# A hybrid decoder stack of RWKV, sparse, memory and cross attention

A Trainium2 kernel in Tile, and a series of changes to it. Each change is traced through the code, then its result is given.

The kernel keeps the residual stream as feature-major pages of 128 partitions by 512 tokens and multiplies them with weights split into high and low float32r parts. `first_block` computes an RWKV branch (`pairs`, `inverse`, `gates`, `chunks`), a sparse attention (`nsa`) and a memory attention, whose results meet in `Y` and pass through `out_proj`; further mixers, cross attention and MLPs follow. The stages are Python generators whose `yield`s mark steps, and the order in which steps are drawn is the program order from which dependencies are derived. Pages come from tagged pools with fixed slot counts (`px`, `wk`, `mp`, `py` and others), and PSUM tiles from the tags `acc`, `psr`, `psc` and `psf`. The framework orders reads and writes of each tile and lets a new tile of a tag wait until an earlier one is released.

## The inputs

The reference program's inputs, by name, type and shape:

~~~text
x: float32 [1, 512, 1024]
mem: float32 [1, 256, 1024]
norm_in_g: float32 [1, 1024]
w_in: float32 [1, 1024, 3596]
rwkv_mu: float32 [1, 2176]
rwkv_w0: float32 [1, 512]
rwkv_w_up: float32 [1, 64, 512]
rwkv_a0: float32 [1, 512]
rwkv_a_up: float32 [1, 64, 512]
rwkv_k_k: float32 [1, 512]
rwkv_k_a: float32 [1, 512]
rwkv_r_k: float32 [1, 8, 64]
rwkv_ln_w: float32 [1, 512]
rwkv_ln_b: float32 [1, 512]
nsa_cmp_pos: float32 [1, 32, 64]
nsa_cmp_k_w1: float32 [1, 2048, 64]
nsa_cmp_k_w2: float32 [1, 64, 64]
nsa_cmp_v_w1: float32 [1, 2048, 64]
nsa_cmp_v_w2: float32 [1, 64, 64]
nsa_gate_b: float32 [1, 12]
nsa_out_g: float32 [1, 256]
mem_norm_g: float32 [1, 1024]
w_mem_kv: float32 [1, 1024, 512]
mem_out_g: float32 [1, 256]
w_out: float32 [1, 1024, 1024]
norm_final_g: float32 [1024]
mem_2: float32 [1, 256, 1024]
ev_norm_2: float32 [1, 1024]
ev_w_in_2: float32 [1, 1024, 1984]
diff_lq1_2: float32 [1, 64]
diff_lk1_2: float32 [1, 64]
diff_lq2_2: float32 [1, 64]
diff_lk2_2: float32 [1, 64]
diff_subln_2: float32 [1, 128]
mla_g_cq_2: float32 [1, 256]
mla_w_uq_2: float32 [1, 256, 768]
mla_g_ckv_2: float32 [1, 128]
mla_w_ukv_2: float32 [1, 128, 1024]
ev_w_out_2: float32 [1, 1024, 1024]
od_norm_2: float32 [1, 1024]
sb_w_in_2: float32 [1, 1024, 3072]
sb_w_out_2: float32 [1, 1024, 1024]
xa_norm_2: float32 [2, 1024]
xa_mem_norm_2: float32 [2, 1024]
xa_wq_2: float32 [2, 1024, 1024]
xa_wkv_2: float32 [2, 1024, 2048]
xa_wo_2: float32 [2, 1024, 1024]
mlp_norm_2: float32 [2, 1024]
mlp_w1_2: float32 [2, 1024, 4096]
mlp_w2_2: float32 [2, 4096, 1024]
final_norm_2: float32 [1024]
~~~

## The kernel

This version passes the check below. Parts that the changes do not touch are left out, as marked.

~~~python
import math
from collections import namedtuple
from contextlib import ExitStack, contextmanager
import numpy as np
import concourse.bass as bass
import concourse.tile as tile
from concourse import mybir
F32 = mybir.dt.float32
F32R = mybir.dt.float32r
BF16 = mybir.dt.bfloat16
AF = mybir.ActivationFunctionType
ALU = mybir.AluOpType
AX = mybir.AxisListType
P = 128
T = 512
D = 1024
NT = 4
KD = 8
CH = 64
NCH = T // CH
MASKED = -float(2.0 ** 100)
EPS = 1e-6
AHEAD = 2
CUT = 12
EARLY, EARLY0 = 30, 30
FF = 4096
_INS = ["x", "mem", "norm_in_g", "w_in", "rwkv_mu", "rwkv_w0", "rwkv_w_up", "rwkv_a0", "rwkv_a_up",
        "rwkv_k_k", "rwkv_k_a", "rwkv_r_k", "rwkv_ln_w", "rwkv_ln_b", "nsa_cmp_pos", "nsa_cmp_k_w1",
        "nsa_cmp_k_w2", "nsa_cmp_v_w1", "nsa_cmp_v_w2", "nsa_gate_b", "nsa_out_g", "mem_norm_g",
        "w_mem_kv", "mem_out_g", "w_out", "norm_final_g", "mem_2", "ev_norm_2", "ev_w_in_2",
        "diff_lq1_2", "diff_lk1_2", "diff_lq2_2", "diff_lk2_2", "diff_subln_2", "mla_g_cq_2",
        "mla_w_uq_2", "mla_g_ckv_2", "mla_w_ukv_2", "ev_w_out_2", "od_norm_2", "sb_w_in_2",
        "sb_w_out_2", "xa_norm_2", "xa_mem_norm_2", "xa_wq_2", "xa_wkv_2", "xa_wo_2", "mlp_norm_2",
        "mlp_w1_2", "mlp_w2_2", "final_norm_2"]
_VECS = [("rwkv_mu", 17), ("rwkv_w0", 4), ("rwkv_a0", 4), ("rwkv_k_k", 4), ("rwkv_k_a", 4),
         ("rwkv_r_k", 4), ("rwkv_ln_w", 4), ("rwkv_ln_b", 4), ("nsa_out_g", 2), ("mem_out_g", 2),
         ("norm_in_g", 8), ("mem_norm_g", 8), ("norm_final_g", 8), ("ev_norm_2", 8), ("od_norm_2", 8),
         ("diff_subln_2", 1), ("mla_g_cq_2", 2), ("mla_g_ckv_2", 1),
         ("xa_norm_2", 16), ("xa_mem_norm_2", 16), ("mlp_norm_2", 16), ("final_norm_2", 8)]
def _tables():
# ... lines 41 to 54 left out
    out["dist"] = np.where((np.arange(T)[None, :] - 3 * P) // CH <= p // CH, -np.abs(p - u) * 8.0,
                           MASKED).astype(np.float32)
    blk = 16 * np.arange(32)[None, None, :] + 31
    tt = (np.arange(NT)[None, :, None] * P + np.arange(P)[:, None, None])
    ok = (blk <= tt) & (np.arange(32)[None, None, :] < 31)
    out["cmpmask"] = ok.reshape(P, NT * 32).astype(np.float32)
    def rope(theta, h):
        inv = (np.float32(theta) ** (-np.arange(h, dtype=np.float32) / np.float32(h))).astype(np.float32)
        ang = (np.arange(T, dtype=np.float32)[:, None] * inv[None, :]).astype(np.float32).astype(np.float64)
        a = np.concatenate([np.cos(ang), np.sin(ang)], 1).astype(np.float32)
        return a.reshape(NT, P, 2 * h).transpose(1, 0, 2).reshape(P, NT * 2 * h)
    out["ropen"] = rope(500000.0, 8)
    out["ropem"] = rope(10000.0, 32)
    return out
def tile_kernel(ctx, tc, a, cst, cols, out, dbg=None):
    nc = tc.nc
    PSUM = bass.MemoryType.PSUM
    V, S, G, PE = nc.vector, nc.scalar, nc.gpsimd, nc.tensor
    NF, NX = (dbg or {}).get("npg", (17, 24))
    def tap(name, ap):
        if dbg is not None and name in dbg:
            nc.gpsimd.dma_start(out=dbg[name], in_=ap)
    const = ctx.enter_context(tc.tile_pool(name="const", bufs=1))
    small = ctx.enter_context(tc.tile_pool(name="small", bufs=4))
    wpool = ctx.enter_context(tc.tile_pool(name="wpool", bufs=2))
    pages = ctx.enter_context(tc.tile_pool(name="pages", bufs=1))
    ps_acc = ctx.enter_context(tc.tile_pool(name="ps_acc", bufs=2, space=PSUM))
    banks = ctx.enter_context(tc.tile_pool(name="banks", bufs=2, space=PSUM))
    def acc_ps():
        return ps_acc.tile([P, 512], F32, name="acc", tag="acc")
    def ps_r():
        return banks.tile([P, 512], F32, name="psr", tag="psr")
    def ps_c():
        return banks.tile([P, 512], F32, name="psc", tag="psc")
    def ps_f():
        return banks.tile([P, 512], F32, name="psf", tag="psf")
    turn = [0]
    def of(*kinds):
        turn[0] += 1
        return kinds[turn[0] % len(kinds)]()
    def ps_x():
        return of(ps_r, ps_c, ps_f)
    def ps_any():
        return of(ps_r, ps_c, ps_f, acc_ps)
    def paged(pool, tag, n):
        return lambda name, dt=F32: pool.tile([P, T], dt, name=name, tag=tag, bufs=n)
    px = paged(pages, "px", 8)
    def pair(name, dt=F32):
        t_ = pages.tile([P, 2, T], dt, name=name, tag="py", bufs=10)
        return t_[:, 0], t_[:, 1]
    role = {}
    def page(kind):
        def new(name, dt=F32):
            return role[kind](name, dt)
        new.__name__ = kind
        return new
    pf, ph, pe, pe1, pet, pot, pss, psq, prb, pcs, pvs, pft, pft1, pyb, pwk, pwt, pyn, pcl, pnk, pmp, pmo = map(
        page, ("pf", "h", "e", "e1", "et", "o", "ss", "sq", "rb", "c", "vs", "ft", "ft1", "yb", "wk", "wt", "yn", "cl", "nk", "mp", "mo"))
    def pgr(name, new):
        return (new(name + "h", F32R), new(name + "l", F32R))
    def ypair(name):
        return pair(name, F32R)
    @contextmanager
    def space(name, side, *kinds, wides=0, mem=0):
        with tc.tile_pool(name=name, bufs=1, side=side, reuse_waits="tile") as pool:
            for *ks, n in kinds:
                for k in ks:
                    role[k] = paged(pool, ks[0], n)
            if wides:
                role["wide"] = lambda name: pool.tile([P, 1024], F32, name=name, tag="wide", bufs=wides)
            if mem:
                role["mem"] = lambda name: pool.tile([P, 256], F32, name=name, bufs=1)
            yield
    def second_pages():
        role.clear()
        ctx.enter_context(space("second", "left", ("pf", NX), ("h", 16), ("e", "e1", 6), ("et", 4), ("o", 4),
                                ("ss", 4), ("sq", 2), ("rb", 2), ("c", 2), mem=1))
    def wide(name):
        return role["wide"](name)
    H = (slice(0, 64), slice(64, 128))
    K = {}
    def load_const(n, new=pf):
        off, w = cols[n]
        K[n] = new("k_" + n)[:, :w] if w > P else small.tile([P, w], F32, name="k_" + n, bufs=1)
        nc.sync.dma_start(out=K[n], in_=cst[:, off:off + w])
        return K[n]
    nvec = sum(n for _, n in _VECS)
    vec = const.tile([P, nvec], F32, name="vec")
    nc.scalar.dma_start(out=vec, in_=a["vecs"])
    off, w = cols["ident"]
    ident = const.tile([P, P], F32, name="ident")
# ... lines 146 to 150 left out
    def vcol(name, j=0):
        return vec[:, VO[name] + j:VO[name] + j + 1]
    ones = const.tile([P, 1], F32, name="ones")
    V.memset(ones, 1.0)
    lam = const.tile([P, 1], F32, name="lam")
    lam_init = 0.8 - 0.6 * math.exp(0.0)
    identb = const.tile([P, P], BF16, name="identb")
    maskb = {n: const.tile([P, P], BF16, name="mb_" + n) for n in ("causal", "strict", "chunk")}
    mhalf = const.tile([P, 64], F32, name="mhalf")
    V.memset(mhalf, -0.5)
    def run(g):
        for _ in g:
            pass
    def split(src, hi, lo, scale=None):
        if scale is None:
            S.copy(hi, src)
            V.tensor_tensor(out=lo, in0=src, in1=hi.bitcast(F32), op=ALU.subtract)
        else:
            S.activation(hi, src, AF.Copy, scale=scale)
            V.scalar_tensor_tensor(out=lo, in0=src, scalar=scale, in1=hi.bitcast(F32), op0=ALU.mult,
                                   op1=ALU.subtract)
    def wsplit(shape, loads):
        raw = wpool.tile(shape, F32, name="wraw", tag="wraw", bufs=2)
        for sel, src in loads:
            nc.sync.dma_start(out=sel(raw), in_=src)
        hi = wpool.tile(shape, F32R, name="whi", tag="whi", bufs=2)
        lo = wpool.tile(shape, F32R, name="wlo", tag="wlo", bufs=2)
        split(raw, hi, lo)
        return hi, lo
    def wunit(W, k0, nk, c0, w):
        rows = lambda k, n, c, w_: W[k * P:(k + n) * P, c:c + w_].rearrange("(k p) c -> p k c", p=P)
        if isinstance(c0, tuple):
            wh = w // len(c0)
            return wsplit([P, nk, w], [(lambda r, i=i: r[:, :, i * wh:(i + 1) * wh], rows(k0, nk, c, wh))
                                       for i, c in enumerate(c0)])
        return wsplit([P, nk, w], [(lambda r: r, rows(k0, nk, c0, w))])
    def proj_T(W, c0, w, X, evac, N=T, k0=0, bank=acc_ps, pre=()):
        nk = len(X)
        if isinstance(c0, tuple):
            parts = [(c0[i:i + 2], 256) for i in range(0, len(c0), 2)]
# ... lines 191 to 193 left out
        for c, cw in parts:
            nm = cw // P
            accs = [bank() for _ in range(nm)]
            for u in range(0, nk, 4):
                hi, lo = pre[u // 4] if pre else wunit(W, k0 + u, 4, c, cw)
                for m in range(nm):
                    for k in range(4):
                        xh, xl = X[u + k]
                        kk = u + k
                        mc = slice(m * P, (m + 1) * P)
                        for i, (l_, r_) in enumerate(((hi, xh), (hi, xl), (lo, xh))):
                            PE.matmul(accs[m][:, :N], l_[:, k, mc], r_[:, :N], start=(kk == 0 and i == 0),
                                      stop=(kk == nk - 1 and i == 2))
                    if u + 4 == nk:
                        evac(m0 + m, accs[m][:, :N])
                    yield
            m0 += nm
    def proj_N(W, c0, w, X, evac, ntok=NT, k0=0, bank=acc_ps):
        nk = len(X)
        for c in range(0, w, 256):
            cw = min(256, w - c)
            units = [wunit(W, k0 + u, 4, c0 + c, cw) for u in range(0, nk, 4)]
            for t in range(ntok):
                acc = bank()
                ts_ = slice(t * P, (t + 1) * P)
                for kk in range(nk):
                    hi, lo = units[kk // 4]
                    xh, xl = X[kk]
                    for i, (l_, r_) in enumerate(((xh, hi), (xh, lo), (xl, hi))):
                        PE.matmul(acc[:, :cw], l_[:, ts_], r_[:, kk % 4, :], start=(kk == 0 and i == 0),
                                  stop=(kk == nk - 1 and i == 2))
                evac(t, c, cw, acc[:, :cw])
                yield
    def proj_wide(W, c0, w, X, evac):
        nk = len(X)
        accs = [bank() for bank in (acc_ps, ps_f) for _ in range(2)]
        for u in range(0, nk, 2):
            hi, lo = wunit(W, u, 2, c0, w)
            for t in range(NT):
                ts_ = slice(t * P, (t + 1) * P)
                for k in range(2):
                    xh, xl = X[u + k]
                    for i, (l_, r_) in enumerate(((xh, hi), (xh, lo), (xl, hi))):
                        PE.matmul(accs[t][:, :w], l_[:, ts_], r_[:, k], start=(u + k == 0 and i == 0),
                                  stop=(u + k == nk - 1 and i == 2))
                if u + 2 == nk:
                    evac(t, 0, w, accs[t][:, :w])
                yield
    def rsqrt(dst, src, scale, eps):
        V.tensor_scalar(dst, src, scale, eps, op0=ALU.mult, op1=ALU.add)
        return G.tensor_tensor(out=dst, in0=dst, in1=mhalf[:, :dst.shape[1]], op=ALU.pow)
    xT = []
    class Norm:
        def __init__(self, gname=None, g0=0, engines=(G,)):
            self.engines = engines
            self.ss = []
            self.gain = vec[:, VO[gname] + g0:VO[gname] + g0 + KD] if gname else None
            self.h = []
# ... lines 252 to 261 left out
        def add(self, j):
            self.square(self.ss, j, xT[j])
            self.part(j)
        def part(self, j):
            self.h.append(pgr("h", ph))
            split(xT[j], self.h[j][0], self.h[j][1], self.gain[:, j:j + 1])
# ... lines 268 to 273 left out
        def natural(self):
            rn = small.tile([P, NT], F32, name="rn", tag="rn", bufs=2)
            rsqrt(rn, self.totals(self.ss), 1.0 / D, EPS)
            return rn
# ... lines 278 to 284 left out
        def finish(self):
            rn = self.natural()
            return rn, self.broadcast(rn)
    class Twice(Norm):
        def __init__(self, first, gname):
            super().__init__(gname, 0, (V,))
            self.first, self.us = first, []
            self.gain = small.tile([P, KD], F32, name="gain2", bufs=1)
            V.tensor_tensor(out=self.gain, in0=vec[:, VO[first]:VO[first] + KD], in1=vec[:, VO[gname]:VO[gname] + KD],
                            op=ALU.mult)
        def part(self, j):
            self.square(self.us, j, xT[j], (G,), vcol(self.first, j))
            super().part(j)
        def finish(self):
            r1 = self.natural()
            r2 = small.tile([P, NT], F32, name="rn2", bufs=1)
# ... lines 301 to 313 left out
        def part(self, j):
            V.tensor_scalar(xT[j], xT[j], vcol("final_norm_2", j), None, op0=ALU.mult)
        def finish(self):
            _, rb = super().finish()
            for j in range(KD):
                (G if j % 4 == 3 else V).tensor_tensor(out=xT[j], in0=xT[j], in1=rb, op=ALU.mult)
                nc.sync.dma_start(out=out[j * P:(j + 1) * P], in_=xT[j])
    def out_proj(W, X, nm):
        def evac(j, ps):
            V.tensor_tensor(out=xT[j], in0=xT[j], in1=ps, op=ALU.add)
            nm.add(j)
        yield from proj_T(W, 0, D, X, evac, bank=ps_any)
    def softmax_map(ps, E, sm, scale=1.0):
        nm = small.tile([P, 1], F32, name="nm", tag="nm")
# ... lines 328 to 331 left out
    def column(name):
        return small.tile([P, 1], F32, name=name, tag=name, bufs=6)
    def times_v(ps, E, n, v, w, eng=None):
        for j in range(n):
            PE.transpose(ps[:, j * P:(j + 1) * P], E[:, j * P:(j + 1) * P], ident)
        ET = pet("ET")
# ... lines 338 to 341 left out
    def heads_rs(sq_of, n, dv, eps, new=psq):
        ss = small.tile([P, n], F32, name="nh_ss", tag="nh_ss" + new.__name__)
# ... lines 344 to 350 left out
        rs = small.tile([P, n], F32, name="nh_rs", tag="nh_rs" + new.__name__)
        rsqrt(rs, ss, 1.0 / dv, eps)
        return rs
    def to_feature(srcs, dst, scale=None, bank=ps_x):
        pt = bank()
        for t in range(NT):
            PE.transpose(pt[:, t * P:(t + 1) * P], srcs[t], ident)
        split(pt, dst[0], dst[1], scale)
    def stack_q(src, dst, scale=None):
        for i in range(2):
            split(src[H[i]], dst[i][H[i]], dst[i][H[1 - i]], scale)
# ... lines 362 to 373 left out
    def whole_v(dst, po, hs, os_):
        S.copy(dst[hs], po[os_])
        V.tensor_tensor(out=dst[hs], in0=po[hs], in1=dst[hs], op=ALU.add)
    def stacked_qk(ps, q, k, lo, t, n, start=True, stop=False):
        ts_ = slice(t * P, (t + 1) * P)
        PE.matmul(ps[:, :n], q[:, ts_], k[:, :n], start=start, stop=False)
        PE.matmul(ps[:, :n], q[:, ts_], lo[:, :n], start=False, stop=stop)
    held = []
    def hold(job):
        held.append(job)
    def release():
        while held:
            held.pop(0)()
    def load_x(each=lambda j: None):
        for j in range(KD):
            t_ = px("xT")
            nc.sync.dma_start(out=t_, in_=a["x"][j * P:(j + 1) * P])
            xT.append(t_)
            each(j)
    def mem_norm(name, gname, g0, res, bank=acc_ps):
# ... lines 394 to 420 left out
        rn = res["rn"] = small.tile([P, 2], F32, name="mrn_" + name, bufs=1)
# ... lines 422 to 428 left out
    def late_constants():
        V.tensor_copy(identb, ident)
        for n in ("causal", "strict", "chunk"):
            off, w = cols[n]
            m = pe("mask")[:, :P]
            nc.sync.dma_start(out=m, in_=cst[:, off:off + w])
            V.tensor_copy(maskb[n], m)
        e = []
        for i in (1, 2):
            lql = pe("lam")
            lq, lk = lql[:, :64], lql[:, 64:128]
            for t_, n in ((lq, f"diff_lq{i}_2"), (lk, f"diff_lk{i}_2")):
                src = a[n]
                nc.sync.dma_start(out=t_, in_=bass.AP(tensor=src.tensor, offset=src.offset, ap=[[0, P], [1, 64]]))
            d_ = small.tile([P, 1], F32, name=f"ld{i}", bufs=1)
            V.scalar_tensor_tensor(out=lq, in0=lq, scalar=1.0, in1=lk, op0=ALU.mult, op1=ALU.mult, accum_out=d_)
            e_ = small.tile([P, 1], F32, name=f"le{i}", bufs=1)
            S.activation(e_, d_, AF.Exp)
            e.append(e_)
        V.tensor_tensor(out=lam, in0=e[0], in1=e[1], op=ALU.subtract)
        V.tensor_scalar(lam, lam, lam_init, None, op0=ALU.add)
    def first_block():
        Y = [None] * KD
        mp, np_, late = {}, {}, []
        with space("first", "left", ("pf", "e", "o", NF - 1), ("vs", 4)), space("yb", "right", ("yb", 4)):
            with space("proj", "right", ("h", 16), ("rb", 1)):
                with space("pu", "left", ("u", 2), wides=1):
                    with space("feat", "left", ("ft", "ss", "sq", 6), ("ft1", 6), ("c", 3)):
                        W, nrm, pre = a["w_in"][0], [], []
                        nm = Norm("norm_in_g", 0, (G, V))
                        def start(j):
                            nm.part(j)
                            if j % 4 == 0:
                                pre.append(wunit(W, j, 4, 2048, 128))
                        load_x(start)
                        h = nm.h
                        def norms():
                            for j in range(KD):
                                nm.square(nm.ss, j, xT[j])
                            nrm.extend(nm.finish())
                        lora = pcs("lora")
                        run(shifted(h, nrm, W, 2048, 128, [lora], [16], norms, pre, ps_f))
                        xT.clear()
                        S.activation(lora[0:64], lora[0:64], AF.Tanh)
                        R = rwkv(h, nrm, W, lora, Y)
                        run(R.pairs())
                    with space("inv", "left", ("lx", 2), wides=3):
                        run(memory_kv(mp))
                        run(R.inverse())
                blk = space("blk", "left", ("wk", 8), ("wt", 2), ("yn", 2), ("cl", 4), ("mp", 4))
                blk.__enter__()
                run(R.gates())
                late_constants()
                run(R.chunks())
                run(nsa_proj(h, nrm, W, np_))
                run(memory_q(h, nrm, W, mp))
            with space("att", "right", ("nk", 4), ("e", 4), ("et", 4), ("mo", 6)):
                ng = nsa(np_, late)
                next(ng)
                run(memory(mp, late))
                run(ng)
                run(late_features(late, Y))
            blk.__exit__(None, None, None)
            load_x()
        second_pages()
        nm = Twice("norm_final_g", "ev_norm_2")
        run(out_proj(a["w_out"][0], Y, nm))
        return nm
    def by_row(dst, rb):
        def evac(m, ps):
            V.tensor_tensor(out=dst[m], in0=ps, in1=rb[:, :ps.shape[1]], op=ALU.mult)
        return evac
    def by_token(dst, rn, eng="a"):
        def evac(t, c, w, ps):
            if eng == "a":
                S.activation(dst(t, c, w), ps, AF.Copy, scale=rn[:, t:t + 1])
            else:
                V.tensor_scalar(dst(t, c, w), ps, rn[:, t:t + 1], None, op0=ALU.mult)
        return evac
    def shifted(h, nrm, W, c0, w, dst, mus, before=None, pre=(), bank=acc_ps):
        def evac(m, ps):
            if before:
                before()
            raw = px("raw")
            V.tensor_tensor(out=raw, in0=ps, in1=nrm[1], op=ALU.mult)
            df = px("df")
            G.tensor_tensor(out=df[:, 1:], in0=raw[:, :T - 1], in1=raw[:, 1:], op=ALU.subtract)
            S.mul(df[:, 0:1], raw[:, 0:1], -1.0)
            V.scalar_tensor_tensor(out=dst[m], in0=df, scalar=vcol("rwkv_mu", mus[m]), in1=raw, op0=ALU.mult,
                                   op1=ALU.add)
        yield from proj_T(W, c0, w, h, evac, bank=bank, pre=pre)
    Rwkv = namedtuple("Rwkv", "pairs inverse gates chunks")
    def rwkv(h, nrm, W, lora, Y):
        NB = 4
# ... lines 523 to 526 left out
        hv = small.tile([P, 4, 4], F32, name="hv", bufs=1)
# ... lines 528 to 536 left out
        rk2 = small.tile([P, 4, 2], F32, name="rk2", bufs=1)
# ... lines 538 to 545 left out
        def quads(out, lhsT, rhs, start=True, stop=True):
            for hs in H:
                PE.matmul(out[hs], lhsT[hs], rhs[hs], start=start, stop=stop)
# ... lines 549 to 551 left out
        def pairs():
            rkv = []
            def project(j):
                rT, kT, vT = px("rT"), px("kT"), pvs("vT")
                yield from shifted(h, nrm, W, (512 + j * P, j * P), 256, [kT, rT], [4 + j, j])
                yield from shifted(h, nrm, W, 1024 + j * P, P, [vT], [8 + j])
                rkv.append((rT, kT, vT))
            def features(j):
                rT, kT, vT = rkv[j]
                bank, new = ((ps_r, pft), (ps_c, pft1))[j % 2]
                pj = slice(j * P, (j + 1) * P)
                pw = bank()
# ... lines 564 to 574 left out
                pcj = small.tile([P, NCH], F32, name=f"pc{j}", bufs=1)
# ... lines 576 to 591 left out
                rn = small.tile([P, 8], F32, name="krn", tag="krn")
# ... lines 593 to 598 left out
                kb, ar = (pages.tile([P, NCH, 2, CH], F32, name=n, tag="py", bufs=10) for n in ("kb", "ar"))
# ... lines 600 to 623 left out
                bon = small.tile([P, 8], F32, name=f"bon{j}", bufs=1)
# ... lines 625 to 628 left out
            for j in range(4):
                if j < 3:
                    run(project(j + 1))
                yield from features(j)
        def gates():
            gt.extend(px("gT") for _ in range(4))
            yield from shifted(h, nrm, W, 1536, 512, gt, [12, 13, 14, 15])
            for j in range(4):
                gate_silu2(gt[j], px)
        St = [None] * 4
        ys = [None] * 4
        Yb = []
        wk = {}
        def inverse():
            Ld = wide("Ld").rearrange("p (i j) -> p i j", j=32)
            V.transpose(out=Ld, in_=Ud)
            Xf = wide("Xd")
            Xd = Xf.rearrange("p (c i) -> p c i", i=32)
            G.memset(Xf, 0.0)
            G.memset(Xf[:, ::33], 1.0)
            yield
            tmp = wide("Xt").rearrange("p (c i) -> p c i", i=32)
            for i in range(31):
                for eng, c0, c1 in ((V, 0, min(i + 1, CUT)), (G, CUT, i + 1)):
                    if c0 < c1:
                        n = (slice(None), slice(c0, c1), slice(i + 1, 32))
                        sh = [P, c1 - c0, 31 - i]
                        eng.tensor_tensor(out=tmp[n], in0=Xd[:, c0:c1, i, None].to_broadcast(sh),
                                          in1=Ld[:, None, i + 1:, i].to_broadcast(sh), op=ALU.mult)
                        eng.tensor_tensor(out=Xd[n], in0=Xd[n], in1=tmp[n], op=ALU.add)
                yield
            Ys = wide("Ys").rearrange("p (i b) -> p i b", b=32)
            V.transpose(out=Ys, in_=Xd.rearrange("p c i -> p i c"))
            Xs = wide("Xs").rearrange("p (c b) -> p c b", b=32)
            V.transpose(out=Xs, in_=Xd)
            for j in range(4):
                bs = slice(8 * j, 8 * j + 8)
                yb = pyb("Yb").rearrange("p (b x i) -> p b x i", x=2, i=32)
                V.tensor_tensor(out=yb, in0=Ys[:, :, bs].rearrange("p i b -> p b i")[:, :, None].to_broadcast(
                    [P, 8, 2, 32]), in1=qm[:, None, :, None].to_broadcast([P, 8, 2, 32]), op=ALU.mult)
                u3 = U12[j // 2][:, 256 * (j % 2):256 * (j % 2) + 256].rearrange("p (b t) -> p b t", t=32)
                pl = (ps_r, ps_c)[j % 2]().rearrange("p (x b t) -> p x b t", x=2, t=32)
                Lx = page("lx")("Lx")[:, :256].rearrange("p (b t) -> p b t", t=32)
                for hh in range(2):
                    q0, q1 = slice(64 * hh, 64 * hh + 32), slice(64 * hh + 32, 64 * hh + 64)
                    for b in range(8):
                        PE.matmul(pl[q1, 0, b], u3[q0, b], Xs[q0, :, 8 * j + b], start=True, stop=True)
                    S.copy(Lx[q1], pl[q1, 0])
                for hh in range(2):
                    q0, q1 = slice(64 * hh, 64 * hh + 32), slice(64 * hh + 32, 64 * hh + 64)
                    for b in range(8):
                        PE.matmul(pl[q0, 1, b], Lx[q1, b], Ys[q1, :, 8 * j + b], start=True, stop=True)
                    S.activation(yb[q0, :, 1], pl[q0, 1], AF.Copy, scale=-1.0)
                Yb.append(yb.rearrange("p b x i -> p b (x i)"))
        order = [(j + i, g) for j in (0, 2) for g in range(2) for i in range(2)]
        def prep(it):
            j, g = order[it]
            bank = ps_r
            cs = range(4 * g, 4 * g + 4)
            two = lambda t_: t_.rearrange("p c s t -> p c (s t)")
            h4 = lambda t_: t_.rearrange("p (h b t) -> p h b t", h=2, t=CH)
            new = (px, pwk, pwk)[it % 3]
            MM, Lk, AL = (h4(t_) for t_ in (new("MM"), new("Lk"), pwt("AL")))
            VS, Kn = b4(new("VS")), b4(new("Kn"))
            An, LV, WT, Gn = AL[:, 0], AL[:, 1], Lk[:, 0], Lk[:, 1]
            mask = lambda lo, p_: prm[p_, None, lo:lo + CH].to_broadcast([p_.stop, NB, CH])
            for h_, hs in enumerate(H):
                pk = b4(bank())
                for bi, c in enumerate(cs):
                    PE.matmul(pk[:, bi], two(KB[j])[hs, c], two(AR[j])[hs, c], start=True, stop=True)
                V.tensor_tensor(out=Lk[0:64, h_], in0=pk[0:64, :, 0:64], in1=mask(0, H[0]), op=ALU.mult)
                V.tensor_tensor(out=MM[:, h_], in0=pk[:, :, 64:], in1=mask(CH, slice(0, P)), op=ALU.mult)
                yield
            pt = b4(bank())
            for bi, c in enumerate(cs):
                PE.transpose(pt[0:64, bi], c3(vs[j])[:, c], ident)
            S.copy(VS[0:64], pt[0:64])
            yield
            pt = bank()
            pa = h4(pt)
            for bi, c in enumerate(cs):
                PE.transpose(b4(pt)[0:64, bi], AR[j][:, c, 0], ident)
            S.copy(An[H[0]], b4(pt)[0:64, :, H[0]])
            V.tensor_copy(An[H[1]], b4(pt)[0:64, :, H[1]])
            yield
            pv = h4(bank())
            for h_, hs in enumerate(H):
                for bi in range(NB):
                    PE.matmul(pv[hs, 0, bi], Lk[0:64, h_, bi], VS[0:64, bi, hs], start=True, stop=True)
# ... lines 718 to 729 left out
            pt = b4(bank())
            for bi, c in enumerate(cs):
                PE.transpose(pt[:, bi], two(KB[j])[:, c], ident)
            S.copy(Kn, pt)
            yield
            if g == 0:
                ys[j] = pyn("yn")
            wk[it] = (MM, Kn, VS, WT, Gn)
        def scan(it):
            j, g = order[it]
            MM, Kn, VS, WT, Gn = wk.pop(it)
            bank = ps_c()
            psa, pS, py = bank[:, 0:64], bank[:, 128:192], b4(bank[:, 256:])
            for bi in range(NB):
# ... lines 744 to 751 left out
                if c < NCH - 1:
                    for h_, hs in enumerate(H):
                        PE.matmul(pS[hs], Kn[:, bi, hs], VS[:, bi, hs], start=True, stop=True)
                    sn = small.tile([P, CH], F32, name="St", tag=f"St{j % 2}", bufs=2)
                    if s0 is None:
                        V.tensor_scalar(sn, pS, pc[j][:, c:c + 1], None, op0=ALU.mult)
                    else:
                        sd = small.tile([P, CH], F32, name="Sd", tag=f"Sd{j % 2}", bufs=1)
# ... lines 760 to 762 left out
                    St[j] = sn
                for h_, hs in enumerate(H):
                    PE.matmul(py[hs, bi], MM[:, h_, bi], VS[:, bi, hs], start=True, stop=s0 is None)
                    if s0 is not None:
# ... lines 767 to 769 left out
        def close(j):
            y3 = c3(ys[j])
            mean = small.tile([P, NCH], F32, name="gmean", tag="gmean")
# ... lines 773 to 792 left out
            split(yT, Y[j][0], Y[j][1])
        def chunks():
            for it in range(AHEAD):
                yield from prep(it)
            for it in range(8):
                yield from scan(it)
                if it + AHEAD < 8:
                    yield from prep(it + AHEAD)
                if order[it][1]:
                    close(order[it][0])
                    yield
        return Rwkv(pairs, inverse, gates, chunks)
    def gate_silu2(x_, new):
        th = new("th")
        S.activation(th, x_, AF.Tanh, scale=0.5)
        V.scalar_tensor_tensor(out=x_, in0=th, scalar=1.0, in1=x_, op0=ALU.add, op1=ALU.mult)
    def gated_out(o, sg, late, y0, gname, oT):
        for q in range(2):
            pt = ps_f()
# ... lines 812 to 819 left out
        late.append((o, y0, gname))
    def gated_nat(o, sg, late, y0, gname):
        for q in range(2):
            o3 = o[q].rearrange("p (a c) -> p a c", c=64)
# ... lines 824 to 828 left out
        late.append((o, y0, gname))
    def late_features(late, Y):
        for o, y0, gname in late:
            for i in range(2):
                Y[y0 + i] = ypair("y")
                to_feature([o[t // 2][:, (t % 2) * 256 + i * P:(t % 2) * 256 + (i + 1) * P] for t in range(NT)],
                           Y[y0 + i], vcol(gname, i), ps_f)
                yield
    def half(pages, t):
        return pages[t // 2][:, (t % 2) * 256:(t % 2) * 256 + 256]
    def nsa_proj(h, nrm, W, res):
        q = [pf("nq") for _ in range(2)]
        sg = [pf("nsg") for _ in range(2)]
        kv = [pf("nkv") for _ in range(NT)]
        yield from proj_N(W, 2176, 512, h, by_token(lambda t, c, w: half((q, sg)[c // 256], t), nrm[0]))
        yield from proj_wide(W, 2688, 396, h, by_token(lambda t, c, w: kv[t][:, :w], nrm[0]))
        res.update(q=q, sg=sg, kv=kv)
    def nsa(proj, late):
# ... lines 847 to 849 left out
        gb = small.tile([P, 12], F32, name="ngb", bufs=1)
        src = a["nsa_gate_b"]
        nc.sync.dma_start(out=gb, in_=bass.AP(tensor=src.tensor, offset=src.offset, ap=[[0, P], [1, 12]]))
        gs = small.tile([P, NT, 4, 3], F32, name="ngs", bufs=1)
# ... lines 854 to 867 left out
        pos = small.tile([P, 16], F32, name="pos", bufs=1)
        S.copy(pos, pp[:, :16])
        h1 = {}
        for n, r0, w1, w2 in (("k", 0, "nsa_cmp_k_w1", "nsa_cmp_k_w2"), ("v", 64, "nsa_cmp_v_w1", "nsa_cmp_v_w2")):
# ... lines 872 to 886 left out
            hb = small.tile([64, 32], F32, name="ch" + n, bufs=1)
# ... lines 888 to 910 left out
        def q_transposed(dst, e_):
            for i in range(2):
                pt = ps_f()
                for t in range(NT):
                    PE.transpose(pt[:, t * P:(t + 1) * P], half(qn, t)[:, i * P:(i + 1) * P], ident)
                e_(dst[i], pt)
        qT = [pmo("nqT") for i in range(2)]
        q_transposed(qT, lambda d_, p_: S.activation(d_, p_, AF.Copy, scale=0.125))
        yield
        pc = ps_f()
        for t in range(NT):
            for i in range(2):
                PE.matmul(pc[:, t * P + 64 * i:t * P + 64 * i + 64], qT[i][:, t * P:(t + 1) * P], kc, start=True, stop=True)
        cm = load_const("cmpmask").rearrange("p (t c) -> p t c", t=NT)
        ci = small.tile([P, NT, 32], F32, name="cinf", bufs=1)
# ... lines 926 to 932 left out
        mx = small.tile([P, 16], F32, name="cmx", bufs=1)
# ... lines 934 to 938 left out
        sm = small.tile([P, 16], F32, name="csm", bufs=1)
# ... lines 940 to 942 left out
        V.tensor_tensor(out=sm, in0=sm, in1=gs.rearrange("p t h b -> p (t h) b")[:, :, 0], op=ALU.mult)
        o = [pmo("no") for _ in range(2)]
        def oat(t):
            return o[t // 2][:, (t % 2) * 256:(t % 2) * 256 + 256].rearrange("p (h d) -> p h d", d=64)
        for t in range(NT):
            pt = ps_f()
            PE.transpose(pt[:, :P], scp[:, t * P:(t + 1) * P], ident)
            ct = pet("cT")
            S.copy(ct[:, :P], pt[:, :P])
            po = ps_f()
            PE.matmul(po[:, :256], ct[:, :P], vc[:, :256], start=True, stop=True)
            V.tensor_tensor(out=oat(t), in0=po[:, :256].rearrange("p (h d) -> p h d", d=64),
# ... lines 955 to 957 left out
        tmp = small.tile([P, 4, 4, 8], F32, name="rtmp", bufs=1)
# ... lines 959 to 973 left out
        for n, c0 in (("s", 140), ("w", 268)):
            pt = ps_f()
            for t in range(NT):
                PE.transpose(pt[0:64, t * P:(t + 1) * P], kv[t][:, c0:c0 + 64], ident)
            kr[n] = pgr("nk" + n, pmp)
            for hh in range(2):
                S.copy(kr[n][0][H[hh]], pt[0:64])
                V.tensor_tensor(out=kr[n][1][H[hh]], in0=pt[0:64], in1=kr[n][0][H[0]].bitcast(F32), op=ALU.subtract)
        yield
        for br, (n, c0) in enumerate((("s", 204), ("w", 332))):
            for t in range(NT):
                n_ = (t + 1) * P
                for hd in range(4):
                    ps = ps_any()
                    stacked_qk(ps, qr[hd], *kr[n], t, max(n_, 256))
                    PE.matmul(ps[:, t * P:n_], identb, maskb["causal"], start=False, stop=True)
                    E = pe("E")
                    sm = column("sm")
                    softmax_map(ps[:, :n_], E[:, :n_], sm)
                    rc = column("rc")
                    V.reciprocal(rc, sm)
                    V.tensor_tensor(out=rc, in0=rc, in1=gs[:, t, hd, 1 + br:2 + br], op=ALU.mult)
                    po = times_v(ps, E, t + 1, lambda k: kv[k][:, c0:c0 + 64], 64,
                                 None)
                    V.scalar_tensor_tensor(out=oat(t)[:, hd], in0=po, scalar=rc, in1=oat(t)[:, hd], op0=ALU.mult,
                                           op1=ALU.add)
                    yield
        yield from gated_nat(o, sg, late, 4, "nsa_out_g")
    def memory_kv(res):
        M = {}
        yield from mem_norm("mem", "mem_norm_g", 0, M)
        hm, mrn, mrb = M["h"], M["rn"], M["rb"]
        kh = [pf("mkh", F32R) for _ in range(2)]
        kl = [pf("mkl", F32R) for _ in range(2)]
        vn = [pf("mvn", F32R) for _ in range(2)]
        half_ = lambda t_, i: t_[:, 256 * i:256 * i + 256]
        def k_evac(m, ps):
            kf = pf("mkf")[:, :256]
            V.tensor_tensor(out=kf, in0=ps, in1=mrb[:, :256], op=ALU.mult)
            stack_k(kf, [half_(kh[m], i) for i in range(2)], [half_(kl[m], i) for i in range(2)])
        yield from proj_T(a["w_mem_kv"][0], 0, 256, hm, k_evac, N=256)
        yield from proj_N(a["w_mem_kv"][0], 256, 256, hm, lambda t, c, w, ps: stack_v(ps, vn[t], 4, mrn[:, t:t + 1]),
                          ntok=2)
        res.update(kh=[half_(kh[i // 2], i % 2) for i in range(4)], kl=[half_(kl[i // 2], i % 2) for i in range(4)], vn=vn)
    def memory_q(h, nrm, W, res):
        q = [pmp("mq", F32R) for _ in range(4)]
        gt = [pf("mgt") for _ in range(2)]
        qsc = small.tile([P, NT], F32, name="mqsc", bufs=1)
        V.tensor_scalar(qsc, nrm[0], 0.125, None, op0=ALU.mult)
        yield from proj_T(W, 3084, 256, h, lambda m, ps: stack_q(ps, q[2 * m:2 * m + 2]))
        yield from proj_N(W, 3340, 256, h, by_token(lambda t, c, w: half(gt, t), nrm[0]))
        res.update(q=q, gt=gt, qsc=qsc)
    def memory(proj, late):
        kh, kl, vn, q, gt, qsc = (proj[n] for n in ("kh", "kl", "vn", "q", "gt", "qsc"))
        for i in range(2):
            gate_silu2(gt[i], pe)
        o = [pmo("mo") for _ in range(2)]
        oT = [pmo("moT") for _ in range(2)]
        for hd in range(4):
            hs = H[hd % 2]
            Es = [pe("mE") for _ in range(2)]
            for t in range(NT):
                ps = ps_f()
                stacked_qk(ps, q[hd], kh[hd], kl[hd], t, 256, stop=True)
                E = half(Es, t)
                sm, rc = column("sm"), column("rc")
                softmax_map(ps[:, :256], E, sm, qsc[:, t:t + 1])
                V.reciprocal(rc, sm)
                V.tensor_scalar(E, E, rc, None, op0=ALU.mult)
                yield
            po = acc_ps()
            for k in range(2):
                pt = ps_f()
                for t in range(NT):
                    PE.transpose(pt[:, t * P:(t + 1) * P], half(Es, t)[:, k * P:(k + 1) * P], ident)
                eh, el = pgr("mET", pet)
                split(pt, eh, el)
                vk = vn[k][:, hd * P:(hd + 1) * P]
                if k:
                    PE.matmul(po[0:64], vk[:, 0:64], el, start=False, stop=False)
                PE.matmul(po, vk, eh, start=k == 0, stop=k == 1)
                if not k:
                    PE.matmul(po[0:64], vk[:, 0:64], el, start=False, stop=False)
                yield
            whole_v(oT[hd // 2], po, hs, H[1 - hd % 2])
        yield from gated_out(o, gt, late, 6, "mem_out_g", oT)
    def rope_natural(src, nh, t, rp):
        co = rp[:, t, None, 0:32].to_broadcast([P, nh, 32])
# ... lines 1062 to 1069 left out
    def even_mixer(nm, nxt, kv0):
        W = a["ev_w_in_2"][0]
        rn, rb = nm.finish()
        h = nm.h
        Y = [None] * KD
# ... lines 1075 to 1082 left out
        Q, KH, KL = [], [], []
        avn = [x_ for _ in range(2) for x_ in pair("avn")]
        cn = [pf("cn") for _ in range(NT)]
        run(proj_wide(W, 1536, 448, h, by_token(lambda t, c, w: cn[t][:, :w], rn)))
        release()
        def diff_proj(i):
            def new(n):
                return [x_ for _ in range(n // 2) for x_ in ypair("aqk")] if i else [pf("aqk", F32R) for _ in range(n)]
            KH.extend(new(4))
            KL.extend(new(4))
            Q.extend(new(4))
            def evac(m, ps):
                f = pf("af")
# ... lines 1096 to 1139 left out
        L = {}
# ... lines 1141 to 1207 left out
        def mla_attention():
            qnT, knT, qr, kr, vn = (L[n] for n in ("qnT", "knT", "qr", "kr", "vn"))
            sc_ = 192.0 ** -0.5
            for hd in range(4):
                o = pot("lo")
                for t in range(NT):
# ... lines 1214 to 1218 left out
                    E = pe("lE")
# ... lines 1220 to 1227 left out
                def finish(o=o, hd=hd):
                    tap(f"ml_{hd}", o)
                    Y[4 + hd] = ypair("y")
                    to_feature([o[:, t * P:(t + 1) * P] for t in range(NT)], Y[4 + hd])
# ... lines 1232 to 1246 left out
    def odd_mixer(nm, nxt, kv1):
        W = a["sb_w_in_2"][0]
        rn, rb = nm.finish()
        h = nm.h
        Y = [None] * KD
        qsc = small.tile([P, NT], F32, name="qsc", bufs=1)
        V.tensor_scalar(qsc, rn, -0.125, None, op0=ALU.mult)
        qsc2 = small.tile([P, NT], F32, name="qsc2", bufs=1)
# ... lines 1255 to 1263 left out
            def q_evac(m, ps):
                stack_q(ps, qs[2 * m:2 * m + 2])
            def k_evac(m, ps):
                kf = pf("skf")
                V.tensor_tensor(out=kf, in0=ps, in1=rb, op=ALU.mult)
                stack_k(kf, kh[2 * m:2 * m + 2], kl[2 * m:2 * m + 2])
            def v_evac(t, c, w, ps):
                stack_v(ps, vn[t], 4, rn[:, t:t + 1])
# ... lines 1272 to 1275 left out
        def sb_attention(gq, R):
            qs, kh, kl, vn = (R[n] for n in "qklv")
            for pr in range(2):
                yf = prb("yf")
                for i in range(2):
                    hs = H[i]
                    po = ps_f()
                    for t0 in (0, 2):
                        B = []
# ... lines 1285 to 1324 left out
        R = [{} for _ in range(4)]
# ... lines 1326 to 1338 left out
    def cross_kv(i, res):
        yield from mem_norm("mem_2", "xa_mem_norm_2", 8 * i, mem2)
        hm, mrn, mrb = mem2["h"], mem2["rn"], mem2["rb"]
        W = a["xa_wkv_2"][i]
# ... lines 1343 to 1377 left out
    def cross(i, kv, nm, nxt):
# ... lines 1379 to 1383 left out
        Y = [None] * KD
        qsc = small.tile([P, NT], F32, name="xqsc", tag="xqsc", bufs=2)
        V.tensor_scalar(qsc, rn, 0.0625, None, op0=ALU.mult)
        def xa_proj(hd, R):
            R["q"] = q = [pgr("xq", pf) for _ in range(2)]
            yield from proj_T(a["xa_wq_2"][i], 256 * hd, 256, h, lambda m, ps: split(ps, *q[m]),
                              bank=acc_ps if hd else ps_any)
        def xa_attention(hd, R):
# ... lines 1392 to 1408 left out
            ET = []
# ... lines 1410 to 1425 left out
        R = [{} for _ in range(4)]
# ... lines 1427 to 1435 left out
    def mlp(i, nm, nxt):
# ... lines 1437 to 1448 left out
        def down(g, F, nx):
            def evac(j, ps):
                V.tensor_tensor(out=xT[j], in0=xT[j], in1=ps, op=ALU.add)
                if nx:
                    nx.add(j)
            yield from proj_T(a["mlp_w2_2"][i], 0, D, F, evac, k0=8 * g, bank=ps_any)
        for g in range(4):
            F = []
# ... lines 1457 to 1488 left out
def _build(nc, inputs):
# ... lines 1490 to 1501 left out
    for n, arr in host.items():
        arr = np.ascontiguousarray(arr)
        arrays[f"in_{n}_dram"] = arr
        args[n] = nc.dram_tensor(f"in_{n}_dram", arr.shape, mybir.dt.from_np(arr.dtype), kind="ExternalInput").ap()
    out = nc.dram_tensor("out_0_dram", (D, T), F32, kind="ExternalOutput").ap()
# ... lines 1507 to 1517 left out
~~~

## The check

Each version is built for the chip and then run in the instruction-level simulator with its race detector on. The run must end, and the outputs must be finite and agree with the reference within bounds. A version can fail by a data race (a PSUM bank conflict among them), a semaphore race, a deadlock, NaN or inf, wrong values, a read of memory that it has not written, or a refusal by the build. The simulator fills memory that was never written with NaN and refuses most reads of bytes that still belong to an earlier tile. Tile gives a tile its slot at its first write; tiles of one tag take their slots in the order in which the code first writes them, while other ready work may be reordered; a deadlock over slots is found when the kernel is built.

## Change 1, to the kernel above

~~~diff
--- before.py
+++ after.py
@@ -1,3 +1,5 @@
+import itertools
+from contextlib import nullcontext
 import math
 from collections import namedtuple
 from contextlib import ExitStack, contextmanager
@@ -70,7 +72,7 @@
     nc = tc.nc
     PSUM = bass.MemoryType.PSUM
     V, S, G, PE = nc.vector, nc.scalar, nc.gpsimd, nc.tensor
-    NF, NX = (dbg or {}).get("npg", (17, 24))
+    NF, NX = (dbg or {}).get("npg", (18, 24))
     def tap(name, ap):
         if dbg is not None and name in dbg:
             nc.gpsimd.dma_start(out=dbg[name], in_=ap)
@@ -161,6 +163,27 @@
     def run(g):
         for _ in g:
             pass
+    def weave(g, n, o, m):
+        z = 0
+        for i, _ in enumerate(g):
+            while z < m and z * n <= i * m:
+                next(o, None)
+                z += 1
+        run(o)
+    def last_matmul():
+        return next(i for i in reversed(nc.cur_bb.bb.instructions) if i.engine == mybir.EngineType.PE)
+    def pace(g, works):
+        works = [[o, m, a_, b_, 0] for o, m, a_, b_ in works]
+        for i, _ in enumerate(g):
+            for w_ in works:
+                o, m, a_, b_, z = w_
+                while z < m and a_ + z * (b_ - a_) / m <= i:
+                    with nullcontext():
+                        next(o, None)
+                    z += 1
+                w_[4] = z
+        for w_ in works:
+            run(w_[0])
     def split(src, hi, lo, scale=None):
         if scale is None:
             S.copy(hi, src)
@@ -472,21 +495,17 @@
                         S.activation(lora[0:64], lora[0:64], AF.Tanh)
                         R = rwkv(h, nrm, W, lora, Y)
                         run(R.pairs())
-                    with space("inv", "left", ("lx", 2), wides=3):
+                    with space("inv", "left", ("lx", 2), ("et", 4), ("mp", 4), wides=3):
                         run(memory_kv(mp))
-                        run(R.inverse())
-                blk = space("blk", "left", ("wk", 8), ("wt", 2), ("yn", 2), ("cl", 4), ("mp", 4))
+                        run(memory_q(h, nrm, W, mp))
+                        weave(R.inverse(), 32, memory(mp, late), 25)
+                blk = space("blk", "left", ("wk", 12), ("wt", 2), ("yn", 2), ("cl", 4), ("mp", 4))
                 blk.__enter__()
-                run(R.gates())
                 late_constants()
-                run(R.chunks())
-                run(nsa_proj(h, nrm, W, np_))
-                run(memory_q(h, nrm, W, mp))
-            with space("att", "right", ("nk", 4), ("e", 4), ("et", 4), ("mo", 6)):
-                ng = nsa(np_, late)
-                next(ng)
-                run(memory(mp, late))
-                run(ng)
+                chunks = R.chunks()
+                pace(itertools.islice(chunks, 68), [(R.gates(), 8, 0, 16), (nsa_proj(h, nrm, W, np_), 24, 16, 66)])
+            with space("att", "right", ("nk", 4), ("e", 4), ("et", 4), ("mo", 4)):
+                pace(chunks, [(nsa(np_, late), 41, 0, 40)])
                 run(late_features(late, Y))
             blk.__exit__(None, None, None)
             load_x()
@@ -687,7 +706,7 @@
             cs = range(4 * g, 4 * g + 4)
             two = lambda t_: t_.rearrange("p c s t -> p c (s t)")
             h4 = lambda t_: t_.rearrange("p (h b t) -> p h b t", h=2, t=CH)
-            new = (px, pwk, pwk)[it % 3]
+            new = pwk
             MM, Lk, AL = (h4(t_) for t_ in (new("MM"), new("Lk"), pwt("AL")))
             VS, Kn = b4(new("VS")), b4(new("Kn"))
             An, LV, WT, Gn = AL[:, 0], AL[:, 1], Lk[:, 0], Lk[:, 1]
@@ -984,7 +1003,7 @@
             for t in range(NT):
                 n_ = (t + 1) * P
                 for hd in range(4):
-                    ps = ps_any()
+                    ps = of(ps_f, acc_ps)
                     stacked_qk(ps, qr[hd], *kr[n], t, max(n_, 256))
                     PE.matmul(ps[:, t * P:n_], identb, maskb["causal"], start=False, stop=True)
                     E = pe("E")
@@ -1027,8 +1046,7 @@
         kh, kl, vn, q, gt, qsc = (proj[n] for n in ("kh", "kl", "vn", "q", "gt", "qsc"))
         for i in range(2):
             gate_silu2(gt[i], pe)
-        o = [pmo("mo") for _ in range(2)]
-        oT = [pmo("moT") for _ in range(2)]
+        o, oT = pair("mo"), pair("moT")
         for hd in range(4):
             hs = H[hd % 2]
             Es = [pe("mE") for _ in range(2)]
~~~

The change moves `memory_q` and `memory` beside `R.inverse()`, paces `R.gates()`, `nsa_proj` and `nsa` against `R.chunks()`, gives `prep` `wk` pages in place of `px` pages, and reassigns several buffers. Two things are to be checked: whether `gate_silu2` on every `gt[j]` is emitted within the eight paced `gates` steps or otherwise before `close(j)` needs it, and whether the `py` slots cover `mo`, `moT`, `kb`, `ar` and `Y` together.

`gates` passes 512 columns through `shifted` to `proj_T`. They form four blocks of 128, each visited for two units of the eight pages of `h`, so there are 8 yields. The loop over `gate_silu2(gt[j], px)` stands behind the eighth yield and needs a ninth `next`. With `m` = 8, `pace` draws the eighth at step 14 and no more; only `run(w_[0])`, after all 68 steps of the slice, resumes `gates`.

The slice takes 68 steps of `chunks`, which has 100 in all. Four closes yield once each, so one `prep` and one `scan` share 96 / 8 = 12 steps. `close(0)` follows five preps and three scans: at most 60 steps, even with all 12 in `prep`. It is therefore emitted inside the slice and, in its lines left out, uses `gt[0]` while that page still holds the raw projection. Program order makes this a legal read, so nothing is refused and `Y[0]` is wrong.

On `py`, `kb` and `ar` take eight slots, `mo` and `moT` two. `KB[0]` and `AR[0]` are last read in printed code by the second `prep` for j = 0, ahead of `close(0)`, so the slots suffice. The output values are wrong.

Verdict: it gives wrong values.

Result: the version gave wrong values.

~~~text
output 0 (1, 512, 1024): relative error 1.199e+00 (under 2e-2 is asked for); farthest at (0, 463, 189): -11.022056579589844 for 6.831878185272217
~~~

## Change 2, to the kernel above

~~~diff
--- before.py
+++ after.py
@@ -1,3 +1,4 @@
+import itertools
 import math
 from collections import namedtuple
 from contextlib import ExitStack, contextmanager
@@ -70,7 +71,7 @@
     nc = tc.nc
     PSUM = bass.MemoryType.PSUM
     V, S, G, PE = nc.vector, nc.scalar, nc.gpsimd, nc.tensor
-    NF, NX = (dbg or {}).get("npg", (17, 24))
+    NF, NX = (dbg or {}).get("npg", (18, 24))
     def tap(name, ap):
         if dbg is not None and name in dbg:
             nc.gpsimd.dma_start(out=dbg[name], in_=ap)
@@ -161,6 +162,27 @@
     def run(g):
         for _ in g:
             pass
+    def weave(g, n, o, m):
+        z = 0
+        for i, _ in enumerate(g):
+            while z < m and z * n <= i * m:
+                next(o, None)
+                z += 1
+        run(o)
+    def last_matmul():
+        return next(i for i in reversed(nc.cur_bb.bb.instructions) if i.engine == mybir.EngineType.PE)
+    def pace(g, works):
+        works = [[o, m, a_, b_, 0] for o, m, a_, b_ in works]
+        for i, _ in enumerate(g):
+            for w_ in works:
+                o, m, a_, b_, z = w_
+                while z < m and a_ + z * (b_ - a_) / m <= i:
+                    with tc.issue_after(last_matmul()):
+                        next(o, None)
+                    z += 1
+                w_[4] = z
+        for w_ in works:
+            run(w_[0])
     def split(src, hi, lo, scale=None):
         if scale is None:
             S.copy(hi, src)
@@ -687,7 +709,7 @@
             cs = range(4 * g, 4 * g + 4)
             two = lambda t_: t_.rearrange("p c s t -> p c (s t)")
             h4 = lambda t_: t_.rearrange("p (h b t) -> p h b t", h=2, t=CH)
-            new = (px, pwk, pwk)[it % 3]
+            new = pwk
             MM, Lk, AL = (h4(t_) for t_ in (new("MM"), new("Lk"), pwt("AL")))
             VS, Kn = b4(new("VS")), b4(new("Kn"))
             An, LV, WT, Gn = AL[:, 0], AL[:, 1], Lk[:, 0], Lk[:, 1]
@@ -984,7 +1006,7 @@
             for t in range(NT):
                 n_ = (t + 1) * P
                 for hd in range(4):
-                    ps = ps_any()
+                    ps = of(ps_f, acc_ps)
                     stacked_qk(ps, qr[hd], *kr[n], t, max(n_, 256))
                     PE.matmul(ps[:, t * P:n_], identb, maskb["causal"], start=False, stop=True)
                     E = pe("E")
@@ -1027,8 +1049,7 @@
         kh, kl, vn, q, gt, qsc = (proj[n] for n in ("kh", "kl", "vn", "q", "gt", "qsc"))
         for i in range(2):
             gate_silu2(gt[i], pe)
-        o = [pmo("mo") for _ in range(2)]
-        oT = [pmo("moT") for _ in range(2)]
+        o, oT = pair("mo"), pair("moT")
         for hd in range(4):
             hs = H[hd % 2]
             Es = [pe("mE") for _ in range(2)]
~~~

The change defines `weave`, `last_matmul` and `pace` without calling them, raises `NF`, has `prep` draw `wk` pages in place of `px` pages, restricts the `nsa` score banks, and moves `mo` and `moT` to `pair` tiles. Two things are to be checked: whether eight `wk` slots hold every `prep` group live under `AHEAD`, and whether ten `py` slots hold `mo`, `moT` and all of `Y` through `late_features`.

Each `prep` takes four `wk` pages: `MM`, `Lk`, `VS` and `Kn`. `WT` and `Gn` are views of `Lk`, and `AL` comes from `pwt`. `chunks` emits `prep(0)` and `prep(1)`, then `scan(it)` before `prep(it + 2)`. `scan(it)` pops `wk[it]` and is its group's last reader. When `prep(it + 2)` first writes, only group `it + 1` still has readers to come, so 4 + 4 = 8 slots are exactly enough, and no `scan` needs anything from a later `prep`. The `px` pages that `prep` gives up leave `gt` more room.

`memory` still runs after `run(R.chunks())`. By then the eight `kb` and `ar` tiles have had all their readers emitted, and `Y[0]` to `Y[3]` hold four `py` slots; `mo` and `moT` make six. `moT` is written by `whole_v` and last goes to `gated_out`, which ends `memory`, while `late` keeps `mo`. `late_features` adds four pairs, giving eight `Y` and `mo`, nine of ten.

Each `nsa` score bank is read before its `yield`, so the two slots each of `psf` and `acc` serve `of(ps_f, acc_ps)` without a circle.

Verdict: it passes the check.

Result: the version passed the check.

## Change 3, on top of change 2

This one passes the check and is taken as given; later changes start from it.

~~~diff
--- before.py
+++ after.py
@@ -494,21 +494,17 @@
                         S.activation(lora[0:64], lora[0:64], AF.Tanh)
                         R = rwkv(h, nrm, W, lora, Y)
                         run(R.pairs())
-                    with space("inv", "left", ("lx", 2), wides=3):
+                    with space("inv", "left", ("lx", 2), ("et", 4), ("mp", 4), wides=3):
                         run(memory_kv(mp))
-                        run(R.inverse())
-                blk = space("blk", "left", ("wk", 8), ("wt", 2), ("yn", 2), ("cl", 4), ("mp", 4))
+                        run(memory_q(h, nrm, W, mp))
+                        weave(R.inverse(), 32, memory(mp, late), 25)
+                blk = space("blk", "left", ("wk", 12), ("wt", 2), ("yn", 2), ("cl", 4), ("mp", 4))
                 blk.__enter__()
-                run(R.gates())
                 late_constants()
-                run(R.chunks())
-                run(nsa_proj(h, nrm, W, np_))
-                run(memory_q(h, nrm, W, mp))
-            with space("att", "right", ("nk", 4), ("e", 4), ("et", 4), ("mo", 6)):
-                ng = nsa(np_, late)
-                next(ng)
-                run(memory(mp, late))
-                run(ng)
+                chunks = R.chunks()
+                pace(itertools.islice(chunks, 68), [(R.gates(), 9, 0, 18), (nsa_proj(h, nrm, W, np_), 25, 18, 66)])
+            with space("att", "right", ("nk", 4), ("e", 4), ("et", 4), ("mo", 4)):
+                pace(chunks, [(nsa(np_, late), 41, 0, 40)])
                 run(late_features(late, Y))
             blk.__exit__(None, None, None)
             load_x()
@@ -1006,7 +1002,7 @@
             for t in range(NT):
                 n_ = (t + 1) * P
                 for hd in range(4):
-                    ps = of(ps_f, acc_ps)
+                    ps = ps_any()
                     stacked_qk(ps, qr[hd], *kr[n], t, max(n_, 256))
                     PE.matmul(ps[:, t * P:n_], identb, maskb["causal"], start=False, stop=True)
                     E = pe("E")
~~~

## Change 4, on top of change 3

~~~diff
--- before.py
+++ after.py
@@ -1,4 +1,5 @@
 import itertools
+from contextlib import nullcontext
 import math
 from collections import namedtuple
 from contextlib import ExitStack, contextmanager
@@ -177,7 +178,7 @@
             for w_ in works:
                 o, m, a_, b_, z = w_
                 while z < m and a_ + z * (b_ - a_) / m <= i:
-                    with tc.issue_after(last_matmul()):
+                    with nullcontext():
                         next(o, None)
                     z += 1
                 w_[4] = z
@@ -1002,7 +1003,7 @@
             for t in range(NT):
                 n_ = (t + 1) * P
                 for hd in range(4):
-                    ps = ps_any()
+                    ps = of(ps_f, acc_ps)
                     stacked_qk(ps, qr[hd], *kr[n], t, max(n_, 256))
                     PE.matmul(ps[:, t * P:n_], identb, maskb["causal"], start=False, stop=True)
                     E = pe("E")
~~~

The change replaces `tc.issue_after(last_matmul())` in `pace` with `nullcontext()` and takes the `nsa` score banks from `ps_f` and `acc_ps` instead of `ps_any`. Two things are to be checked: whether the paced work is ordered correctly against `chunks` by its tile dependencies alone, and whether the `psf` and `acc` slots suffice for all tiles that `nsa` holds at once beside `chunks`.

`gates` writes `gt`, and `close(j)` needs it. The ninth `next` of `gates` comes at `i` = 16 and emits all four `gate_silu2` calls, while `close(0)` stands behind five preps of at least five yields each, 25 steps. `nsa_proj` has 8 yields in `proj_N` and 16 in `proj_wide`; its 25th `next` runs `res.update`, and the `run(w_[0])` that closes the first `pace` leaves it finished before `nsa` is first drawn. Both hand-overs go through tiles, whose reads and writes are tracked in program order. The removed edges ordered PE issue without synchronising, so no data relied on them.

In the printed code `prep` uses `ps_r` and `scan` uses `ps_c`, so `psf` and `acc` serve the paced work. `gates` ends before `nsa_proj` starts at step 18. `proj_wide` then holds two `acc` and two `psf` tiles, all four slots, and evacuates them before `nsa` begins. Inside `nsa`, the loop over `t` takes one `pt` and then one `po`, within the two `psf` slots. A score step takes one tile from `of(ps_f, acc_ps)` and consumes it before its `yield`, so a released slot always follows.

Verdict: it passes the check.

Result: the version passed the check.
